# A change to a kernel

A Trainium2 kernel in raw Bass. Each change is traced through the code before it is run; then its result is given, and at the end why.

## The inputs

From the reference program:

~~~python
D_MODEL = 1024
BATCH = 1
SEQ = 256
DEPTH = 2
ROPE_THETA = 10000.0
EPS = 1e-6
LN_EPS = 1e-5
MLA_H = 8
MLA_NOPE = 64
MLA_ROPE = 32
MLA_V = 64
Q_LORA = 256
KV_LORA = 128
ATTN_BLOCK = 128
GDN_H = 4
GDN_DK = 128
GDN_DV = 128
CONV_W = 4
GDN_CHUNK = 64
ML_H = 4
ML_DK = 64
ML_DV = 128
ML_CHUNK = 64
SWA_H = 8
SWA_KV = 2
SWA_D = 64
WINDOW = 128
N_EXPERTS = 64
N_GROUPS = 8
TOPK_GROUPS = 4
TOP_K = 8
D_EXPERT = 256
D_SHARED = 256
ROUTED_SCALE = 2.5
DISPATCH_BLOCK = 128
DN_ALPHA = (2 * DEPTH) ** 0.25
DN_BETA = (8 * DEPTH) ** -0.25
EV_SIZES = (Q_LORA, KV_LORA + MLA_ROPE, GDN_H * GDN_DK, GDN_H * GDN_DK, GDN_H * GDN_DV, GDN_H, GDN_H, GDN_H * GDN_DV)
OD_SIZES = (ML_H * ML_DK, ML_H * ML_DK, ML_H * ML_DV, ML_H, ML_H, ML_H * ML_DV, SWA_H * SWA_D, SWA_KV * SWA_D, SWA_KV * SWA_D)
EV_IN = sum(EV_SIZES)
OD_IN = sum(OD_SIZES)
EV_MIX = MLA_H * MLA_V + GDN_H * GDN_DV
OD_MIX = ML_H * ML_DV + SWA_H * SWA_D
kernel_name = "hybrid_mla_gdn_mlstm_swa_moe_deepnorm"
~~~

The reference program's inputs, by name, type and shape:

~~~text
x: float32 [1, 256, 1024]
positions: int32 [1, 256]
ev_w_in: float32 [1, 1024, 2472]
mla_q_norm: float32 [1, 256]
mla_w_qb: float32 [1, 256, 768]
mla_kv_norm: float32 [1, 128]
mla_w_kvb: float32 [1, 128, 1024]
gdn_conv: float32 [1, 4, 1536]
gdn_a_log: float32 [1, 4]
gdn_dt_bias: float32 [1, 4]
gdn_norm: float32 [1, 128]
ev_w_out: float32 [1, 1024, 1024]
od_w_in: float32 [1, 1024, 2312]
mlstm_b_i: float32 [1, 4]
mlstm_b_f: float32 [1, 4]
mlstm_norm: float32 [1, 512]
swa_sinks: float32 [1, 8]
od_w_out: float32 [1, 1024, 1024]
ln1_g: float32 [2, 1024]
ln1_b: float32 [2, 1024]
router_w: float32 [2, 1024, 64]
router_b: float32 [2, 64]
moe_w_gate: float32 [2, 64, 1024, 256]
moe_w_up: float32 [2, 64, 1024, 256]
moe_w_down: float32 [2, 64, 256, 1024]
shared_w_gate: float32 [2, 1024, 256]
shared_w_up: float32 [2, 1024, 256]
shared_w_down: float32 [2, 256, 1024]
ln2_g: float32 [2, 1024]
ln2_b: float32 [2, 1024]
~~~

## The kernel

This version passes the check below. Parts that the changes do not touch are left out, as marked.

~~~python
from contextlib import ExitStack
import numpy as np
import concourse.bass as bass
from concourse import mybir
F32 = mybir.dt.float32
BF16 = mybir.dt.bfloat16
F32R = mybir.dt.float32r
I32 = mybir.dt.int32
ALU = mybir.AluOpType
ACT = mybir.ActivationFunctionType
AX = mybir.AxisListType
P = 128
D = 1024
S = 256
NT = S // P
KD = D // P
# ... lines 17 to 22 left out
FE = 256
KF = FE // P
# ... lines 25 to 28 left out
RESID_OFFSET = 221120
SHARED_OFFSET = 204736
# ... lines 31 to 49 left out
def named(**parts):
    return type("Parts", (), parts)
# ... lines 52 to 66 left out
def zeroed(nc, made):
    numbers = sorted(sem.num for sem in made.values())
    first = numbers[0]
    for i, n in enumerate(numbers):
        if i + 1 == len(numbers) or numbers[i + 1] != n + 1:
            nc.gpsimd.sem_clear(range(first, n + 1))
            first = numbers[i + 1] if i + 1 < len(numbers) else 0
# ... lines 74 to 80 left out
def over(ap, axis, n):
# ... lines 82 to 84 left out
    return v.to_broadcast(shape)
def persistent(ctx, nc):
# ... lines 87 to 89 left out
    k.x = sb("x_tokens", [P, NT, D])
# ... lines 91 to 93 left out
    k.w_down_both = sb("w_down_ring", [P, 4, KF, D])
    k.w_down = [k.w_down_both[:, i] for i in range(4)]
    k.ln = sb("ln_gain_bias", [P, 2, D])
# ... lines 97 to 117 left out
    k.over_dram = nc.dram_tensor("overflow_table", [MAX_OVER, 4], I32, kind="Internal").ap()
# ... lines 119 to 132 left out
    step = Chain(pool, s.constants)
# ... lines 134 to 138 left out
    step(nc.gpsimd.affine_select(out=k.ident[:], in_=k.ident[:], pattern=[[-1, P]],
                                 compare_op=ALU.not_equal, fill=1.0, base=0, channel_multiplier=1))
    step(nc.gpsimd.tensor_copy(k.ident_bf[:], k.ident[:]))
    step(nc.gpsimd.affine_select(out=k.before_bf[:], in_=k.ones_bf[:], pattern=[[1, P]],
                                 compare_op=ALU.is_gt, fill=0.0, base=0, channel_multiplier=-1))
    step(nc.gpsimd.affine_select(out=k.earlier8[:], in_=k.earlier8[:], pattern=[[1, GROUPS], [-1, GROUPS]],
                                 compare_op=ALU.is_gt, fill=0.0, base=0, channel_multiplier=0))
    step(nc.gpsimd.affine_select(out=k.upto[:], in_=k.ones[:], pattern=[[1, P]],
                                 compare_op=ALU.is_ge, fill=0.0, base=0, channel_multiplier=-1))
    step(nc.gpsimd.affine_select(out=k.no_later[:, P:2 * P], in_=k.no_later[:, P:2 * P], pattern=[[-1, P]],
                                 compare_op=ALU.is_ge, fill=NEG, base=0, channel_multiplier=1))
    step(nc.gpsimd.affine_select(out=k.no_later_T[:], in_=k.no_later_T[:], pattern=[[1, P]],
                                 compare_op=ALU.is_ge, fill=NEG, base=0, channel_multiplier=-1))
    step(nc.gpsimd.affine_select(out=k.off_strict[:], in_=k.off_strict[:], pattern=[[-1, P]],
                                 compare_op=ALU.is_gt, fill=-NEG, base=0, channel_multiplier=1))
    step(nc.gpsimd.affine_select(out=k.block8[:], in_=k.block8[:], pattern=[[-8, P // 8], [0, 8]],
                                 compare_op=ALU.is_ge, fill=0.0, base=0, channel_multiplier=1))
    step(nc.gpsimd.affine_select(out=k.block8[:], in_=k.block8[:], pattern=[[8, P // 8], [0, 8]],
                                 compare_op=ALU.is_ge, fill=0.0, base=7, channel_multiplier=-1))
def residual(nc, k, w, t, half):
    cols = slice(half * BANK, (half + 1) * BANK)
    return nc.vector.scalar_tensor_tensor(w.resid[:, t, cols], k.x[:, t, cols], ALPHA, k.psum[:, 2 * t + half, :],
                                          ALU.mult, ALU.add)
def statistics(nc, dve, step, w, t, half):
    return nc.vector.bn_stats(w.bn[:, t, half, :], w.resid[:, t, half * BANK:(half + 1) * BANK])
def gain_centred(nc, k, w, t, centre, op):
    return nc.vector.scalar_tensor_tensor(w.resid[:, t, :], w.resid[:, t, :], centre, k.ln[:, 0, :], op, ALU.mult)
def scale_shifted(nc, k, w, t):
    return nc.vector.scalar_tensor_tensor(k.x[:, t, :], w.resid[:, t, :], w.rstd[:, t:t + 1], k.ln[:, 1, :], ALU.mult, ALU.add)
def layer_norm_tiles(sb, resid):
    return dict(resid=resid, bn=sb("bn", [P, NT, 2, 6]), meanvar=sb("meanvar", [P, NT, 2]),
# ... lines 170 to 176 stand in the diff
            "match match_bf quad_gates slot_gates gates_read silu h up gather_a gather_b xsel_a xsel_b turned turned_sb "
            "gates matchT half_combined match_turned high_a high_b low_a low_b "
            "down_a down_b combined "
            "y_ready variance root resid1 centred1 act_ln normed stored eps")
def load_up(sp, k, d, layer, slot, pair, which, sem):
    sp.dma_start(k.w_up[slot][:].rearrange("p a k f -> p (a k f)").unsqueeze(1).unsqueeze(1),
                 d.moe_up[layer, bass.ds(pair, 1), :, bass.ds(which, 1)].rearrange("i p j n -> p i j n")).then_inc(sem, 16)
def load_down(sp, place, d, layer, pair, which, sem):
    sp.dma_start(place.rearrange("p j n -> p (j n)").unsqueeze(1).unsqueeze(1),
                 d.moe_down[layer, bass.ds(pair, 1), :, bass.ds(which, 1)].rearrange("i p j n -> p i j n")).then_inc(sem, 16)
def load_up_pair(sp, k, d, layer, par, pair, sem):
    sp.dma_start(k.w_up_both[:, 2 * par:2 * par + 2].rearrange("p e a k f -> p (e a k f)").unsqueeze(1),
                 d.moe_up[layer, bass.ds(pair, 1)].rearrange("i p j n -> p i (j n)")).then_inc(sem, 16)
def load_down_pair(sp, places, d, layer, pair, sem):
    sp.dma_start(places.rearrange("p e j n -> p (e j n)").unsqueeze(1),
                 d.moe_down[layer, bass.ds(pair, 1)].rearrange("i p j n -> p i (j n)")).then_inc(sem, 16)
def load_early_experts(sp, k, d, layer, x, places_0_1_free):
    sp.dma_start(k.router_w[:], d.router_w[layer].rearrange("(p k) e -> p k e", k=KD)).then_inc(x.router, 16)
    sp.dma_start(k.router_b[:], d.router_b[layer:layer + 1].to_broadcast([P, N_EXP])).then_inc(x.router, 16)
    for e in range(2):
        places_0_1_free(e)
        load_up(sp, k, d, layer, e, 0, e, x.gu0)
    load_down_pair(sp, k.w_down_both[:, 0:2], d, layer, 0, x.dn0)
def output_and_experts(nc, k, d, layer, x, s, border, chunks, mixer, out=None, fetch_next=None):
    end = STAGE_OFFSET
    def at(name, shape, dt, offset):
        return nc.alloc_sbuf_tensor_at(f"moe{layer}_{name}", shape, dt, offset=offset)
    def sb(name, shape, dt=F32):
# ... lines 205 to 207 left out
        assert end <= SHARED_OFFSET
        return at(name, shape, dt, place)
    w1 = named(**layer_norm_tiles(lambda n, sh: sb(f"mix_{n}", sh), at("mix_resid", [P, NT, D], F32, RESID_OFFSET)))
    w = named(**layer_norm_tiles(sb, at("resid", [P, NT, D], F32, RESID_OFFSET)))
    x_low = at("x_low", [P, NT, KD, P], F32R, RESID_OFFSET)
    x_high = sb("x_high", [P, NT, KD, P], F32R)
# ... lines 214 to 217 left out
    shared_w = at("shared_weights", [P, 2, KD, FE], F32, SHARED_OFFSET)
    high = at("out_high", [P, D], F32R, SHARED_OFFSET)
    low = at("out_low", [P, D], F32R, SHARED_OFFSET + 4 * D)
    matchT = at("matchT", [P, 4, P], F32R, SHARED_OFFSET + 8 * D)
    shared_wd = k.mixT[:].rearrange("p (j c) t -> p j (c t)", j=KF)
# ... lines 223 to 225 left out
    hT = at("hT", [P, KF * P], F32, end)
# ... lines 227 to 236 left out
    sel = sb("sel", [P, NT, N_EXP])
    sel_bf = sb("sel_bf", [P, NT, N_EXP], BF16)
    gsum = sb("gsum", [P, NT])
    ginv = sb("ginv", [P, NT])
    gate = sb("gate", [P, NT, N_EXP])
    gate_parts = sb("gate_parts", [P, NT, N_EXP, 3], BF16)
    place = sb("place", [P, NT, N_EXP])
    sh = sb("shared_h", [P, NT, FE])
    ssilu = sb("shared_silu", [P, NT, FE])
    shT = sb("shared_hT", [P, NT, KF, P])
    count = sb("expert_tokens", [MAX_OVER, NT, N_EXP])
    over1 = sb("over_32", [MAX_OVER, NT, N_EXP])
    over2 = sb("over_64", [MAX_OVER, NT, N_EXP])
    c1 = sb("extra", [MAX_OVER, N_EXP])
    c2 = sb("earlier_expert", [MAX_OVER, N_EXP])
    c3 = sb("extra_before", [MAX_OVER, N_EXP])
    table = sb("table", [MAX_OVER, 4])
    table_i = sb("table_i", [MAX_OVER, 4], I32)
    back_i = at("back_i", [P, MAX_OVER, 4], I32, SHARED_OFFSET + 15 * D)
    back = at("back", [P, MAX_OVER, 4], F32, SHARED_OFFSET + 13 * D)
# ... lines 257 to 262 stand in the diff
        return 7 if early else 6
    def filled(kk):
        return xsel[:, kk, :].rearrange("p (e t s) -> p t e s", e=8, t=NT)
    def gathered(kk):
        return k.psum[:, gather_bank[kk], :].rearrange("p (t e s) -> p t e s", t=NT, e=8)
    def up_view(slot, kk):
        return k.w_up[slot][:, :, kk, :]
    def pe_up(slots, i, taken=None):
        for kk in range(KD):
            if taken is not None and kk == KD - 2:
                nc.tensor.wait_ge(s.xsel_a, taken)
            if taken is not None and kk == KD - 1:
                nc.tensor.wait_ge(s.xsel_b, taken)
            for e in range(2):
                own = (2 * i + e) * SLOTS
                last = nc.tensor.matmul(k.psum[e * SLOTS:(e + 1) * SLOTS, 6, :], xsel[:, kk, own:own + SLOTS],
                                        up_view(slots[e], kk), start=kk == 0, stop=kk == KD - 1)
        return last
    def pe_gather(taken, matched):
        pe_wait = nc.tensor.wait_ge
        pe_wait(s.match, matched)
        for kk in range(KD):
            if kk >= 3:
                pe_wait((s.xsel_a, s.xsel_b)[(kk - 3) % 2], taken + (kk - 3) // 2 + 1)
            for t in range(NT):
                cols = slice(t * 8 * CAPACITY, (t + 1) * 8 * CAPACITY)
                for part in (x_high, x_low):
                    last = nc.tensor.matmul(k.psum[:, gather_bank[kk], cols], part[:, t, kk, :],
                                            match[:, t].rearrange("p e s -> p (e s)"), start=part is x_high, stop=part is x_low)
            last.then_inc((s.gather_a, s.gather_b)[kk % 2], 1)
    def pe_gather_two(bank):
        for c in range(4):
            for t in range(NT):
                cols = slice(c * P + t * 2 * CAPACITY, c * P + (t + 1) * 2 * CAPACITY)
                for part in (x_high, x_low):
                    last = nc.tensor.matmul(k.psum[:, bank, cols], part[:, t, 4 * (bank - 4) + c, :],
                                            match[:, t, 0:2, :].rearrange("p e s -> p (e s)"), start=part is x_high,
                                            stop=part is x_low)
        return last
    def two_filled(first):
        return [xsel[:, first:first + 4, 0:P].rearrange("p c (e t s) -> p c t e s", e=2, t=NT)[:, :, t] for t in range(NT)]
# ... lines 304 to 313 left out
    def pe_turn(early=False):
        for j in range(KF):
# ... lines 316 to 322 left out
    def pe_combine(i, step, begin=False, done=None):
# ... lines 324 to 326 left out
                    e = half if step == 0 else 1 - half
                    rows = slice((e * NT + t) * CAPACITY, (e * NT + t + 1) * CAPACITY)
                    last = nc.tensor.matmul(k.psum[:, 2 * t + half, :], matchT[rows, i, :], o[rows, half * BANK:(half + 1) * BANK],
                                            start=begin and step == 0 and o is high, stop=True, skip_group_check=True)
                    if done is not None and o is low:
                        last.then_inc(done, 1)
        return last
    def pe_down(places, half, bank):
        for j in range(KF):
            for e in range(2):
                last = nc.tensor.matmul(k.psum[e * SLOTS:(e + 1) * SLOTS, bank, :], hT[:, j * P + e * SLOTS:j * P + (e + 1) * SLOTS],
                                        places[e][:, j, half * BANK:(half + 1) * BANK],
                                        start=j == 0, stop=j == KF - 1)
        return last
    def flat(ap):
        return ap.rearrange("p a b -> p (a b)")
    gu, dn = [x.gu0, x.gu1], [x.dn0, x.dn1]
    def sync(sp):
# ... lines 345 to 372 stand in the diff
                refill_down(2 * i + par, i, par, 2 * i + par - 1)
        sp.wait_ge(s.table_back, 16)
        n_over = sp.value_load(k.over_dram[0:1, 2:3], min_val=0, max_val=MAX_OVER)
        with sp.If(n_over > 0):
            sp.wait_ge(s.combined, PAIRS)
            with sp.Fori(0, (n_over + 1) // 2) as i:
                experts = [sp.value_load(k.over_dram[bass.ds(2 * i + j, 1), 0:1], min_val=0,
                                         max_val=N_EXP - 1) for j in range(2)]
                sp.wait_ge(s.combined, i + PAIRS + 2)
                for j, e in enumerate(experts):
                    load_up(sp, k, d, layer, 2 + j, e // 2, e % 2, gu[1])
                    load_down(sp, k.w_down[2 + j], d, layer, e // 2, e % 2, gu[1])
        if fetch_next is not None:
            fetch_next(sp)
        if out is not None:
            sp.wait_ge(s.normed, 1)
            sp.dma_start(out[0:P, :], k.x[:, 0, :]).then_inc(s.stored, 16)
            sp.wait_ge(s.normed, 2)
            sp.dma_start(out[P:, 0:BANK], k.x[:, 1, 0:BANK]).then_inc(s.stored, 16)
            sp.wait_ge(s.stored, 48)
    def tensor(pe):
        mixer.tensor(pe)
        if layer:
            pe.wait_ge(border.cleared, 2)
        for t in range(NT):
            mixer.mixed_tile(pe, t)
            for half in range(2):
                output_product(nc, k, t, half, chunks, begin=False).then_inc(s.mixed, 1)
        def turn_x(t):
            pe.wait_ge(s.normed1, t + 1)
            for b in range(2):
                for c in range(4):
                    last = nc.tensor.transpose(k.psum[:, 4 + b, c * P:(c + 1) * P], k.x[:, t, 4 * b + c:D:KD], k.ident[:])
                last.then_inc(s.xT_psum, 1)
# ... lines 407 to 418 left out
        pe.wait_ge(x.router, 32)
# ... lines 420 to 432 left out
        pe.wait_ge(s.parts, NT)
# ... lines 434 to 438 left out
        def shared_down(t, half):
            for j in range(KF):
                nc.tensor.matmul(k.psum[:, 2 * t + half, :], shT[:, t, j, :], shared_wd[:, j, half * BANK:(half + 1) * BANK],
                                 start=False, stop=True, skip_group_check=True)
        def first_two_pairs():
# ... lines 444 to 449 left out
            pe_turn(early=True).then_inc(s.turned, 1)
# ... lines 451 to 455 left out
            pe.wait_ge(dn[0], 16)
            pe_down(k.w_down[0:2], 0, 4).then_inc(s.down_a, 1)
            pe_down(k.w_down[0:2], 1, 7).then_inc(s.down_b, 1)
            pe.wait_ge(s.shared_h, NT)
            pe.wait_ge(s.h, 2)
            for t in range(NT):
                for j in range(KF):
                    last = nc.tensor.transpose(k.psum[:, 6, (t * KF + j) * P:(t * KF + j + 1) * P],
# ... lines 464 to 469 left out
            pe_turn(early=True).then_inc(s.turned, 1)
# ... lines 471 to 473 left out
            pe.wait_ge(dn[1], 16)
            pe_down(k.w_down[2:4], 0, 4).then_inc(s.down_a, 1)
            pe_down(k.w_down[2:4], 1, 7).then_inc(s.down_b, 1)
            pe.wait_ge(s.shared_hT, 1)
        def pair(q, i, first=False, final=False):
            p, par = 4 * q + i, i % 2
            slots, turn = (2 * par, 2 * par + 1), 2 * q + i // 2
# ... lines 481 to 483 left out
            pe.wait_ge(gu[par], 16 * (turn + 1) + 16)
# ... lines 485 to 489 left out
            if i == 3 and not final:
                pe_gather(4 * (q + 1), q + 2)
                pe.wait_ge(s.quad_gates, q + 2)
                pe.wait_ge(s.match_bf, q + 2)
                pe.wait_ge(s.xsel_b, 4 * q + 7)
                pe_slot_gates().then_inc(s.slot_gates, 1)
            pe_combine((i - 1) % 4, 0).then_inc(s.half_combined, 1)
            pe.wait_ge(s.h, p + 1)
            pe_turn().then_inc(s.turned, 1)
            pe.wait_ge(s.half_combined, p)
            pe_combine((i - 1) % 4, 1).then_inc(s.combined, 1)
            if i == 0:
                pe_turn_match().then_inc(s.match_turned, 1)
            if first and i == 2:
                pe.wait_ge(s.shared_wd, 16)
                shared_down(0, 0)
                shared_down(0, 1)
            pe.wait_ge(s.turned_sb, p + 1)
# ... lines 508 to 516 stand in the diff
            pe_down(down_places, 0, 4).then_inc(s.down_a, 1)
            pe_down(down_places, 1, 7).then_inc(s.down_b, 1)
        first_two_pairs()
        for i in range(2, 4):
            pair(0, i, first=True)
        with pe.Fori(1, QUADS - 1) as q:
            for i in range(4):
                pair(q, i)
        for i in range(3):
            pair(QUADS - 1, i, final=True)
        pe.wait_ge(s.table_back, 16)
        n_over = pe.value_load(k.over_dram[0:1, 2:3], min_val=0, max_val=MAX_OVER)
        pair(QUADS - 1, 3, final=True)
        shared_down(1, 0)
        pe.wait_ge(s.low_a, PAIRS)
        pe.wait_ge(s.low_b, PAIRS)
        with pe.If(n_over < 1):
            pe_combine(3, 0).then_inc(s.half_combined, 1)
# ... lines 535 to 537 left out
        with pe.If(n_over > 0):
# ... lines 539 to 543 left out
            with pe.Fori(0, (n_over + 1) // 2) as i:
# ... lines 545 to 554 left out
                pe_turn_match(1).then_inc(s.turned, 1)
                pe.wait_ge(s.turned_sb, 2 * i + PAIRS + 2)
                pe_down(k.w_down[2:4], 0, 4)
                pe_down(k.w_down[2:4], 1, 7).then_inc(s.down_b, 1)
# ... lines 559 to 563 left out
    def scalar(act):
        mixer.scalar(act)
# ... lines 566 to 571 left out
        def take_xT(t):
            for b in range(2):
                act.wait_ge(s.xT_psum, 2 * t + b + 1)
                nc.scalar.copy(k.xT[:, 4 * b:4 * b + 4, t * P:(t + 1) * P],
                               k.psum[:, 4 + b, :].rearrange("p (c n) -> p c n", c=4)).then_inc(s.xT, 1)
        def high_part(t):
            act.wait_ge(s.normed1, t + 1)
            nc.scalar.copy(x_high[:, t], k.x[:, t, :].rearrange("p (c k) -> p k c", k=KD)).then_inc(s.x_high, 1)
# ... lines 580 to 603 left out
        def take_turned(p, early=False):
            act.wait_ge(s.turned, p + 1)
# ... lines 606 to 609 left out
        def take_high(p):
            act.wait_ge(s.down_a, p + 1)
            nc.scalar.copy(high[:, 0:BANK], k.psum[:, 4, :]).then_inc(s.high_a, 1)
            act.wait_ge(s.down_b, p + 1)
# ... lines 614 to 635 left out
        act.dma_start(back_i[:].rearrange("p b c -> p (b c)"),
                      k.over_dram.rearrange("b c -> (b c)").unsqueeze(0).to_broadcast([P, MAX_OVER * 4])
# ... lines 638 to 647 left out
        with act.If(n_over > 0):
            with act.Fori(0, (n_over + 1) // 2) as i:
# ... lines 650 to 655 left out
                act.wait_ge(s.turned, i + PAIRS + 1)
                nc.scalar.copy(hT[:], last_ps[:, 0:FE]).then_inc(s.turned_sb, 1)
                nc.scalar.copy(matchT[:, 0, :], k.psum[:, 5, 0:P]).then_inc(s.turned_sb, 1)
                act.wait_ge(s.down_b, i + PAIRS + 1)
                nc.scalar.copy(high[:, 0:BANK], k.psum[:, 4, :]).then_inc(s.high_a, 1)
                nc.scalar.copy(high[:, BANK:], last_ps).then_inc(s.high_a, 1)
        if layer == 0:
# ... lines 663 to 665 left out
        if out is not None:
# ... lines 667 to 670 left out
            nc.scalar.activation(w.off_mean[:], w.total[:], ACT.Copy, scale=-1.0 / D).then_inc(s.centred1, 1)
# ... lines 672 to 675 left out
            nc.scalar.activation(w.root[:, 1:2], w.squares[:], ACT.Sqrt, scale=1.0 / D, bias=w.ln_eps[:, 0:1]).then_inc(s.root, 1)
# ... lines 677 to 681 left out
    def gpsimd(pool):
        mixer.gpsimd(pool)
# ... lines 684 to 690 left out
        if layer == 0:
            border.clear_mixer()
            pool.engine_nop().then_inc(border.cleared, 1)
    def vector(dve):
        mixer.vector(dve, Chain(dve, mixer.vec))
        if layer:
            dve.wait_ge(border.cleared, 2)
        step = Chain(dve, s.dve)
# ... lines 699 to 711 left out
        def low_part(t):
            dve.wait_ge(s.x_high, t + 1)
            dve.wait_ge(s.normed1, t + 1)
            nc.vector.tensor_tensor(x_low[:, t], k.x[:, t, :].rearrange("p (c k) -> p k c", k=KD), x_high[:, t],
                                    ALU.subtract).then_inc(s.parts, 1)
# ... lines 717 to 726 left out
        dve.wait_ge(x.router, 32)
# ... lines 728 to 732 left out
        other, own = over(gscore[:], 2, GROUPS), over(gscore[:], 3, GROUPS)
        step(nc.vector.tensor_tensor(cmp_a[:], other, own, ALU.subtract))
        step(nc.vector.scalar_tensor_tensor(cmp_b[:], cmp_a[:], 0.0, over(k.earlier8[:], 1, NT), ALU.is_equal, ALU.mult))
# ... lines 736 to 739 left out
        step(nc.vector.tensor_tensor(grouped, grouped, over(cap[:], 3, GROUP), ALU.min))
# ... lines 741 to 747 left out
        def match_matrix(q):
            slot = over(over(k.slot_no[:], 1, 8), 1, NT)
            places = over(place[:, :, bass.ds(8 * q, 8)], 3, CAPACITY)
# ... lines 751 to 810 left out
                match_matrix(q + 1)
            if i == 3 and not final:
                for c in range(KD // 2):
                    take_selected(4 * (q + 1), c)
                dve.wait_ge(s.slot_gates, q + 2)
                dve.wait_ge(s.h, p + 1)
                read_slot_gates()
            take_low(p)
        gated_h(0, 0)
        shared_h(0)
        gated_h(0, 1)
        shared_h(1)
        take_low(0)
        dve.wait_ge(s.shared_hT_psum, 1)
        nc.vector.tensor_copy(shT[:].rearrange("p t j c -> p (t j c)"), k.psum[:, 6, :]).then_inc(s.shared_hT, 1)
        take_low(1)
        for i in range(2, 4):
            pair(0, i)
# ... lines 829 to 834 stand in the diff
        n_over = dve.value_load(k.over_dram[0:1, 2:3], min_val=0, max_val=MAX_OVER)
        with dve.If(n_over > 0):
            nc.vector.tensor_copy(back[:], back_i[:]).then_inc(s.gates, 1)
            dve.wait_ge(s.gates, 2)
            dve.wait_ge(s.combined, PAIRS + 1)
            slot = over(k.slot_no[:], 1, NT)
            with dve.Fori(0, (n_over + 1) // 2) as i:
                experts = [dve.value_load(k.over_dram[bass.ds(2 * i + j, 1), 0:1], min_val=0,
                                          max_val=N_EXP - 1) for j in range(2)]
                dve.wait_ge(s.combined, i + PAIRS + 2)
                for j, e in enumerate(experts):
                    nc.vector.tensor_scalar(shifted[:, :, j], place[:, :, bass.ds(e, 1)].rearrange("p t o -> p (t o)"),
                                            back[:, bass.ds(2 * i + j, 1), 1], None, ALU.subtract
                                            ).then_inc(s.match, 1)
                    dve.wait_ge(s.match, 4 * i + 2 * j + QUADS + 1)
                    nc.vector.tensor_tensor(match_bf[:, j], slot, over(shifted[:, :, j], 2, CAPACITY), ALU.is_equal)
                    nc.vector.tensor_tensor(match[:, :, j, :], slot, over(shifted[:, :, j], 2, CAPACITY),
                                            ALU.is_equal).then_inc(s.match, 1)
# ... lines 853 to 867 left out
        dve.wait_ge(s.tables, 32)
# ... lines 869 to 899 left out
        else:
            for half in range(2):
                part = slice(half * BANK, (half + 1) * BANK)
                nc.vector.scalar_tensor_tensor(k.x[:, 1, part], w.resid[:, 1, part], w.rstd[:, 1:2], k.ln[:, 1, part], ALU.mult,
# ... lines 904 to 907 left out
EVEN_SEMAPHORES = dict(
    evp="small w1 w2 vec lat_psum lat g_psum tap conv g freq angle sines",
    mla="root normed latT_psum latT q_psum kv_psum q_sb kv_sb q_ready k_ready "
        "qkT_psum qT kT scores masked max probs scaled turned pT mixed done act_ssq",
# ... lines 912 to 944 left out
def even_first_loads(sp, k, d, first):
    xT, w0 = k.xT[:].rearrange("p k t -> p (k t)"), latent_columns(k)
    for quarter, here in enumerate((first.in_0, first.in_1, first.in_2, first.in_3)):
# ... lines 948 to 952 left out
def attention_tensor(nc, pe, s, k, a, meanwhile=None):
    for t in range(NT):
# ... lines 955 to 966 left out
        for half in range(2):
# ... lines 968 to 974 left out
            last.then_inc(s.turned, 1)
# ... lines 976 to 985 left out
def attention_scalar(nc, act, s, k, a, meanwhile=None):
    for t in range(NT):
# ... lines 988 to 997 left out
        for half in range(2):
            act.wait_ge(s.turned, 2 * t + half + 1)
# ... lines 1000 to 1003 left out
def attention_vector(nc, dve, step, s, k, a, meanwhile=None):
    for t in range(NT):
        keys = (t + 1) * P
        for b in range(4):
            dve.wait_ge(s.scores, 4 * t + b + 1)
            if t:
                dve.wait_ge(s.turned, 2)
            nc.vector.tensor_tensor(a.pr[:, 2 * b:2 * b + 2, 0:keys],
                                    k.psum[:, 4 + b, :].rearrange("p (h c) -> p h c", h=2)[:, :, 0:keys],
                                    over(a.mask[:, 2 * P - keys:], 1, 2), ALU.add).then_inc(s.masked, 1)
# ... lines 1014 to 1037 left out
def rope(nc, step, tmp, first, second, out1, out2, c, sn):
    n = first.shape[1]
    t1, t2, t3, t4 = (x[:, 0:n, :] for x in tmp)
    cc, ss = over(c, 1, n), over(sn, 1, n)
    step(nc.vector.tensor_tensor(t1, first, cc, ALU.mult))
    step(nc.vector.tensor_tensor(t2, second, ss, ALU.mult))
    step(nc.vector.tensor_tensor(t3, second, cc, ALU.mult))
    step(nc.vector.tensor_tensor(t4, first, ss, ALU.mult))
# ... lines 1046 to 1067 left out
def even_mixer(nc, k, d, e, first, x, border, s, m, g):
# ... lines 1069 to 1073 left out
    def again(name, shape, offset):
        return nc.alloc_sbuf_tensor_at(f"even_{name}", shape, F32, offset=offset)
# ... lines 1076 to 1113 left out
    mqT = again("qT", [MLA_QK, MLA_H, S], at_raw)
    wide = again("wide", [P, NT, C], at_pT)
    q, kk_ = again("q", [P, NT, C], at_raw), again("k", [P, NT, C], at_raw + 4 * NT * C)
    v, kb = again("gv", [P, NT, C], at_kT), again("kb", [P, NT, C], at_kT + 4 * NT * C)
    A, B, Z = (again(n, [P, NT, C], at_qk + 4 * NT * C * i) for i, n in enumerate(("ma", "mb", "mz")))
    Cm = again("mc", [P, NT, C], at_v)
    D_tb, Dn_b = again("decay_t_block", [P, NT, C], at_pT), again("decay_n_block", [P, NT, C], at_pT + 4 * NT * C)
    qg1, kg0 = again("qg1", [P, C], at_latT), again("kg0", [P, C], at_acc)
    kbg1, qgT1 = again("kbg1", [P, C], at_v_raw), again("qgT1", [P, H, GD], at_v_raw + 4 * C)
    st = again("state", [P, C], at_tmp)
# ... lines 1124 to 1142 left out
    per_head = lambda ap: over(ap, 2, GD)
    V_STAGES, A_STAGES = (1, 2, 3, 4, 5, 6, 7, 8), (1, 2, 4, 5, 6, 7, 9)
    def reached(stages, n, t):
        return NT * sum(1 for y in stages if y < n) + t + 1
    def sync(sp):
        even_first_loads(sp, k, d, first)
        sp.dma_start(e.cols[:], d.even_cols).then_inc(s.small, 16)
        sp.dma_start(pos_i[:], d.positions_by_tile).then_inc(s.small, 16)
        sp.dma_start(e.a_log[:], d.gdn_a_log.to_broadcast([P, GH])).then_inc(k.s_gdn_w, 16)
        sp.dma_start(e.dt_bias[:], d.gdn_dt_bias.to_broadcast([P, GH])).then_inc(k.s_gdn_w, 16)
        for i, sem in enumerate((s.w1, s.w2, k.s_gv_w)):
            sp.dma_start(slot(1 + i), d.ev_columns[i]).then_inc(sem, 16)
        sp.dma_start(wq, d.mla_w_qb[0].rearrange("(c p) n -> p c n", p=P)).then_inc(k.s_mla_w, 16)
        sp.dma_start(wkv, d.mla_w_kvb[0]).then_inc(k.s_mla_w, 16)
        sp.wait_ge(s.lat_psum, NT)
        sp.dma_start(slot(0), d.ev_columns[3]).then_inc(k.s_z_w, 16)
        sp.dma_start(k.x[:], d.x.rearrange("b (t p) n -> p (b t) n", p=P)).then_inc(first.x, 16)
        sp.dma_start(e.o_gain[:], d.gdn_norm.to_broadcast([P, GD])).then_inc(k.s_gain, 16)
        for i, src in enumerate((d.ln1_g, d.ln1_b)):
            sp.dma_start(k.ln[:, i, :], src[0:1].to_broadcast([P, D])).then_inc(k.s_out_w, 16)
        for half, (used, n) in enumerate(((s.g_psum, QK_CHUNKS), (s.g_psum, G_CHUNKS))):
# ... lines 1164 to 1169 stand in the diff
            for kk in rows:
                last = nc.tensor.matmul(k.psum[:, 5 + t, 0:EV_LAT + 2 * GH], k.xT[:, kk, t * P:(t + 1) * P],
                                        w0[:, kk, :], start=kk == 0, stop=kk == KD - 1)
            return last
        for quarter, here in enumerate((first.in_0, first.in_1, first.in_2)):
            pe.wait_ge(here, 32)
            for t in range(NT):
                latents(t, range(2 * quarter, 2 * quarter + 2))
        pe.wait_ge(first.in_3, 32)
        for t in range(NT):
            latents(t, range(KD - 2, KD)).then_inc(s.lat_psum, 1)
        pe.wait_ge(border.constants, CONSTANT_STEPS)
        def summed_gates():
            pe.wait_ge(g.gates, 1)
            for t in range(NT):
                nc.tensor.matmul(k.psum[:, 7, t * H:(t + 1) * H], k.upto[:], w.g[:, t, :], start=True, stop=True)
                last = nc.tensor.matmul(k.psum[:, 7, (NT + t) * H:(NT + t + 1) * H], k.ones[:], w.g[:, t, :],
                                        start=True, stop=True)
# ... lines 1188 to 1218 left out
        for t in range(NT):
# ... lines 1220 to 1229 left out
            last.then_inc(m.kv_psum, 1)
# ... lines 1231 to 1318 left out
        def turn(t, b, src):
            for h in range(H):
                cols = slice(h * P, (h + 1) * P)
                nc.tensor.transpose(k.psum[:, 4 * t + b, cols], src[:, t, cols], k.ident[:])
        def product(n, t):
# ... lines 1324 to 1331 left out
            if n == 4:
                turn(t, 1, Z)
# ... lines 1334 to 1401 left out
    def scalar(act):
# ... lines 1403 to 1428 left out
        def take_latents(t):
# ... lines 1430 to 1433 left out
            act.wait_ge(m.kv_psum, t + 1)
# ... lines 1435 to 1527 left out
    def gpsimd(pool):
# ... lines 1529 to 1536 left out
        nc.gpsimd.tensor_copy(wide[:].rearrange("p t (h c) -> p (t h) c", h=H),
                              over(w.g.rearrange("p t h -> p (t h)"), 2, GD)).then_inc(g.wide, 1)
        pool.wait_ge(g.decay, 2 + 2 * NT)
        pool.wait_ge(m.done, 4)
        for t in range(NT):
            nc.gpsimd.tensor_tensor(heads(D_tb[:, t, :]), heads(D_t[:, t, :]), over(blk[:], 1, H), ALU.mult).then_inc(g.masks, 1)
            nc.gpsimd.tensor_tensor(heads(Dn_b[:, t, :]), heads(Dn[:, t, :]), over(k.block8[:], 1, H), ALU.mult).then_inc(g.masks, 1)
# ... lines 1544 to 1553 left out
    def vector(dve, step):
# ... lines 1555 to 1575 left out
        step(nc.vector.tensor_tensor(w.x, decay, over(e.dt_bias[:], 1, NT), ALU.add))
# ... lines 1577 to 1619 left out
        for t in range(NT):
            step(nc.vector.tensor_copy(kc[:, t, :, MLA_N:], over(krot[:, t, :], 1, MH)))
# ... lines 1622 to 1658 left out
        one = over(k.ident[:], 1, H)
# ... lines 1660 to 1670 left out
        def evict(n, t):
# ... lines 1672 to 1675 left out
            elif n in (1, 5):
# ... lines 1677 to 1695 left out
        for t in range(NT):
# ... lines 1697 to 1704 left out
            step(nc.vector.tensor_tensor(heads(o[:, t, :]), heads(o[:, t, :]), over(e.o_gain[:], 1, H), ALU.mult))
            step(nc.vector.tensor_tensor(o[:, t, :], o[:, t, :], e.z[:, t, :], ALU.mult))
            nc.vector.engine_nop().then_inc(g.on, 1)
        dve.wait_ge(first.x, 16)
    return named(sync=sync, tensor=tensor, mixed_tile=mixed_tile, scalar=scalar, gpsimd=gpsimd, vector=vector, vec=s.vec,
                 over=lambda sp: sp.wait_ge(g.onT, NT))
# ... lines 1711 to 1737 left out
ODD_SEMAPHORES = dict(
    odp="bias sq_w qk_w kv_w v_w o_w out_w small zeros mask xT_psum xT skv_psum skv sq_psum sq roped mq_psum mk_psum mqT mkT "
        "gates_psum gates_read vec vec_gates act_gates",
    win="v_psum v o_psum o qT_psum kT_psum qT kT scores masked max sunk sink_exp probs scaled turned pT mixed done",
    mem="rows wide_psum cols_psum cols floor qk_psum exps_in exps pairs out_psum num ssq root normed turned mixed")
def odd_mixer(nc, k, d, x, moe, border, p, w, m):
# ... lines 1744 to 1748 left out
    def again(name, shape, offset):
        return nc.alloc_sbuf_tensor_at(f"odd_{name}", shape, F32, offset=offset)
# ... lines 1751 to 1756 left out
    gate_o = take("gate_o", [P, NT, C])
    m_gain = take("m_gain", [P, C])
    rows = {n: take(n, [LH, S]) for n in ("decay", "rest", "stab")}
    sq = take("sq", [P, NT, WH, WD])
    sv = take("sv", [P, NT, WKV, WD])
    sinks = take("sinks", [P, WH])
    nat_gates = take("gates", [P, NT, 2 * LH])
    mx, nb, den, dinv, sunk = (take(n, [P, WH]) for n in ("max", "negmax", "den", "dinv", "sunk"))
    cols = take("cols", [P, 2 * NT, H])
    floor, m_den, m_rden, ssq, root = (take(n, [P, NT, H]) for n in ("floor", "m_den", "m_rden", "ssq", "root"))
    at_gates = end
    raw_i, raw_f, lp, run, off = (take(n, [LH, S]) for n in ("raw_i", "raw_f", "lp", "run", "none"))
    g = named(**{n: take(n, [LH, S])[:] for n in ("mag", "t", "u", "d", "tiny", "log")})
    assert end <= SHARED_OFFSET - 8 * KF * D
    sel = again("head_rows", [H, H, P], at_gates)
    ex = again("exps", [P, H, S + P], at_gates + 4 * C)
    pT = again("pT", [P, 2, 2, WH // 2 * P], SHARED_OFFSET)
    tmp = [again(f"tmp{i}", [P, WH, WD // 2], SHARED_OFFSET + 4 * WH * WD // 2 * i) for i in range(4)]
# ... lines 1775 to 1780 stand in the diff
    group = WH // WKV
    a = named(pr=pr, pT=pT, mx=mx, nb=nb, den=den, dinv=dinv, sunk=sunk, scale=float(WD ** -0.5), mask=window, sinks=sinks, chunk=4,
              qT=lambda h, t: qT[:, h // 2, t * P:(t + 1) * P],
              kT=lambda h, keys: kT[:, h // group, h % 2, 0:keys],
              v=lambda h, kt: sv[:, kt, h // group, :])
    win = d.od_w_in[0].rearrange("(p k) n -> p k n", k=KD)
    kv_w = k.w_down_both[:, 0:2].rearrange("p e j n -> p (e j n)").rearrange("p (k n) -> p k n", k=KD)
    KV, KVG = 2 * WKV * WD, 2 * WKV * WD + 2 * LH
    heads = lambda ap: ap.rearrange("p (h c) -> p h c", h=H)
    bank = lambda b: k.psum[:, b, :]
    wide = lambda h: k.psum[:, 4 + h // 2, (h % 2) * S:(h % 2 + 1) * S]
    pair_bank = (7, 6, 1, 3)
    kv_bank, sq_bank = (6, 0), (7, 1)
    def first_loads(sp):
        sp.wait_ge(border.cleared, 1)
        for i, src in enumerate((d.mlstm_b_i, d.mlstm_b_f)):
            sp.dma_start(k.gate_bias[:, i:i + 1], src.rearrange("o h -> h o")).then_inc(p.bias, 16)
        sp.wait_ge(moe.up, PAIRS - 1)
        sp.dma_start(columns_of(k, 1), win[:, :, OD_SQ:OD_SK]).then_inc(p.sq_w, 16)
        sp.dma_start(columns_of(k, 0), win[:, :, 0:OD_V]).then_inc(p.qk_w, 16)
        sp.wait_ge(moe.down_b, PAIRS - 1)
        sp.dma_start(kv_w[:, :, 0:KV], win[:, :, OD_SK:OD_END]).then_inc(p.kv_w, 16)
        sp.dma_start(kv_w[:, :, KV:KVG], win[:, :, OD_GATES:OD_O]).then_inc(p.kv_w, 16)
    def sync(sp):
        sp.wait_ge(moe.y_ready, 2 * NT)
        sp.dma_start(columns_of(k, 2), win[:, :, OD_V:OD_GATES]).then_inc(p.v_w, 16)
        sp.dma_start(columns_of(k, 3), win[:, :, OD_O:OD_SQ]).then_inc(p.o_w, 16)
        sp.wait_ge(moe.normed, NT)
        sp.dma_start(m_gain[:], d.mlstm_norm.to_broadcast([P, C])).then_inc(p.small, 16)
        sp.dma_start(sinks[:], d.swa_sinks.to_broadcast([P, WH])).then_inc(p.small, 16)
        for i, src in enumerate((d.ln1_g, d.ln1_b)):
            sp.dma_start(k.ln[:, i, :], src[1:2].to_broadcast([P, D])).then_inc(p.out_w, 16)
        sp.wait_ge(border.cleared, 2)
        sp.wait_ge(p.sq_psum, NT)
        load_early_experts(sp, k, d, 1, x, lambda e: sp.wait_ge(p.mk_psum, 1))
        for half, used in enumerate((w.v_psum, w.o_psum)):
# ... lines 1817 to 1822 stand in the diff
            pe.wait_ge(moe.normed, t + 1)
            for b in range(2):
                for c in range(4):
                    last = nc.tensor.transpose(k.psum[:, 4 + b, c * P:(c + 1) * P], k.x[:, t, 4 * b + c:D:KD], k.ident[:])
                last.then_inc(p.xT_psum, 1)
        def tokens(t, weights, place):
            for kk in range(KD):
                last = nc.tensor.matmul(place, k.xT[:, kk, t * P:(t + 1) * P], weights[:, kk, :], start=kk == 0, stop=kk == KD - 1)
            return last
        def channels(i, b):
            for c in range(2):
                for kk in range(KD):
                    last = nc.tensor.matmul(k.psum[:, b, c * S:(c + 1) * S], columns_of(k, 0)[:, kk, i * OD_K + c * P:i * OD_K + (c + 1) * P],
                                            k.xT[:, kk, :], start=kk == 0, stop=kk == KD - 1)
            return last
        turn_x(0)
        pe.wait_ge(p.kv_w, 32)
        for t in range(NT):
# ... lines 1841 to 1868 left out
        def meanwhile(t):
# ... lines 1870 to 1875 left out
            else:
# ... lines 1877 to 1882 left out
                for i, r in enumerate(("rest", "stab")):
# ... lines 1884 to 1901 left out
        for t in range(NT):
            for h in range(H):
                place = k.psum[:, 4 + 2 * t + h // 2, (h % 2) * (LV + 1):(h % 2 + 1) * (LV + 1)]
                for kt in range(t + 1):
                    first = S if kt else t * P
                    last = nc.tensor.matmul(place, weights[:, h, first:first + P], v1[:, kt, h, :], start=kt == 0, stop=kt == t)
# ... lines 1908 to 1910 left out
    def mixed_tile(pe, t):
        def turned(u):
# ... lines 1913 to 1916 left out
            last.then_inc(m.turned, 1)
        if t == 0:
            turned(0)
            output_product(nc, k, 1, 1, WINDOWED, begin=True)
            turned(1)
        pe.wait_ge(m.mixed, t + 1)
    def scalar(act):
        def take_xT(t):
            for b in range(2):
                act.wait_ge(p.xT_psum, 2 * t + b + 1)
# ... lines 1927 to 1979 left out
        for t in range(NT):
            act.wait_ge(m.turned, t + 1)
# ... lines 1982 to 1998 left out
    def vector(dve, step):
# ... lines 2000 to 2023 left out
        def meanwhile(t):
            if t == 0:
# ... lines 2026 to 2030 left out
                step(nc.vector.tensor_copy(sel[:], over(k.ident[0:H, 0:H], 2, P)))
# ... lines 2032 to 2049 left out
            dve.wait_ge(m.qk_psum, h + 1)
            nc.vector.tensor_tensor(weights[:, h, :], ex[:, h, :], k.psum[:, pair_bank[h], 0:S + P], ALU.mult).then_inc(m.pairs, 1)
        dve.wait_ge(m.floor, 1)
        def sums(t):
            dve.wait_ge(m.num, 2 * t + 2)
            step(nc.vector.scalar_tensor_tensor(m_den[:, t, :], num[:, t, :, LV], -1.0, num[:, t, :, LV], ALU.mult, ALU.max))
            step(nc.vector.tensor_tensor(m_den[:, t, :], m_den[:, t, :], floor[:, t, :], ALU.max))
            step(nc.vector.reciprocal(m_rden[:, t, :], m_den[:, t, :]))
            step(nc.vector.tensor_tensor(heads(o[:, t, :]), num[:, t, :, 0:LV], over(m_rden[:, t, :], 2, LV), ALU.mult))
            step(nc.vector.tensor_tensor(squares[:, t, :], o[:, t, :], o[:, t, :], ALU.mult))
            nc.vector.tensor_reduce(ssq[:, t, :], heads(squares[:, t, :]), AX.X, ALU.add).then_inc(m.ssq, 1)
        def gated(t):
            dve.wait_ge(m.root, t + 1)
            step(nc.vector.reciprocal(root[:, t, :], root[:, t, :]))
            step(nc.vector.tensor_tensor(heads(o[:, t, :]), heads(o[:, t, :]), over(root[:, t, :], 2, LV), ALU.mult))
            nc.vector.tensor_tensor(o[:, t, :], o[:, t, :], gate_o[:, t, :], ALU.mult).then_inc(m.normed, 1)
        sums(0)
        sums(1)
        gated(0)
        gated(1)
    return named(sync=sync, tensor=tensor, mixed_tile=mixed_tile, scalar=scalar, gpsimd=gpsimd, vector=vector, vec=p.vec,
                 first_loads=first_loads, over=lambda sp: sp.wait_ge(m.turned, NT))
def decoder_trunk(nc, d):
    with ExitStack() as ctx:
        k = persistent(ctx, nc)
        border = semaphores(ctx, nc, "border", "cleared zeros constants")
        made_mixer, made_experts = allocated(nc, EVEN_SEMAPHORES), allocated(nc, EXPERT_SEMAPHORES)
        border.clear_mixer, border.clear_experts = (lambda: zeroed(nc, made_mixer)), (lambda: zeroed(nc, made_experts))
        x, moe = semaphore_groups(made_experts, EXPERT_SEMAPHORES)
        *even, first = semaphore_groups(made_mixer, EVEN_SEMAPHORES)
        odd = semaphore_groups(renamed(made_mixer, ODD_SEMAPHORES), ODD_SEMAPHORES)
        e = even_shared(ctx, nc, k, first)
        even_part = even_mixer(nc, k, d, e, first, x, border, *even)
        odd_part = odd_mixer(nc, k, d, x, moe, border, *odd)
        layers = (output_and_experts(nc, k, d, 0, x, moe, border, DELTA, even_part, fetch_next=odd_part.first_loads),
                  output_and_experts(nc, k, d, 1, x, moe, border, MEMORY, odd_part, out=d.out[0]))
        border.last_root = lambda act: layers[0].last_root(act, 1)
        with nc.Block(no_gpsimd_drain=True) as block:
            @block.sync
            def _(sp):
                for layer in layers:
                    layer.sync(sp)
            @block.tensor
            def _(pe):
                for layer in layers:
                    layer.tensor(pe)
            @block.scalar
            def _(act):
                for layer in layers:
                    layer.scalar(act)
            @block.gpsimd
            def _(pool):
                constants_gpsimd(nc, k, border, pool)
                for layer in layers:
                    layer.gpsimd(pool)
            @block.vector
            def _(dve):
                constants_vector(nc, k, border)
                for layer in layers:
                    layer.vector(dve)
# ... lines 2110 to 2112 left out
INPUTS = ("x", "positions", "ev_w_in", "mla_q_norm", "mla_w_qb", "mla_kv_norm", "mla_w_kvb", "gdn_conv", "gdn_a_log",
          "gdn_dt_bias", "gdn_norm", "ev_w_out", "od_w_in", "mlstm_b_i", "mlstm_b_f", "mlstm_norm", "swa_sinks", "od_w_out",
          "ln1_g", "ln1_b", "router_w", "router_b", "moe_w_gate", "moe_w_up", "moe_w_down", "shared_w_gate", "shared_w_up",
          "shared_w_down", "ln2_g", "ln2_b")
# ... lines 2117 to 2119 left out
def laid_out(inputs):
# ... lines 2121 to 2131 left out
    layers, experts = arrays["moe_w_gate"].shape[:2]
    rows = lambda name, *lead: arrays[name].reshape(*lead, P, KD * FE)
    arrays["moe_up"] = np.stack([rows("moe_w_gate", layers, experts), rows("moe_w_up", layers, experts)], axis=3)
    arrays["moe_up"] = arrays["moe_up"].reshape(layers, experts, P, 2 * KD * FE)
    arrays["moe_down"] = arrays["moe_w_down"].reshape(layers, experts, KF, P, D).transpose(0, 1, 3, 2, 4)
    arrays["moe_down"] = arrays["moe_down"].reshape(layers, experts, P, KF * D)
    arrays["shared_up"] = np.stack([rows("shared_w_gate", layers), rows("shared_w_up", layers)], axis=2)
    arrays["shared_up"] = arrays["shared_up"].reshape(layers, P, 2 * KD * FE)
    arrays["shared_down"] = arrays["shared_w_down"].reshape(layers, KF, P, D).transpose(0, 2, 1, 3).reshape(layers, P, KF * D)
    arrays["moe_up"] = arrays["moe_up"].reshape(layers, experts // 2, 2, P, 2 * KD * FE).transpose(0, 1, 3, 2, 4)
    arrays["moe_down"] = arrays["moe_down"].reshape(layers, experts // 2, 2, P, KF * D).transpose(0, 1, 3, 2, 4)
    return {name: np.ascontiguousarray(arrays[name]) for name in LAID_OUT}
def kernel(**inputs):
# ... lines 2145 to 2151 left out
    d.out = nc.dram_tensor("out_x", [1, S, D], F32, kind="ExternalOutput").ap()
# ... lines 2153 to 2155 left out
~~~

## The check

Each version is built for the chip and then run in the instruction-level simulator with its race detector on. The run must end, and the outputs must be finite and agree with the reference within bounds. A version can fail by a data race, a semaphore race, a deadlock, NaN or inf, wrong values, a read of memory that it has not written, or a refusal by the build. The simulator fills memory that was never written with NaN and refuses most reads of bytes that still belong to an earlier tile.

## Change 1, to the kernel above

~~~diff
--- before.py
+++ after.py
@@ -170,7 +170,7 @@
                 root=sb("root", [P, NT]), rstd=sb("rstd", [P, NT]), ln_eps=sb("ln_eps", [P, 1]), early=sb("early", [P, 1]),
                 total=sb("total", [P, 1]), off_mean=sb("off_mean", [P, 1]), squares=sb("squares", [P, 1]))
 EXPERT_SEMAPHORES = dict(
-    experts="router gu0 gu1 dn0 dn1 dn_extra",
+    experts="router gu0 gu1 dn0 dn1 dn_extra dn_gain dn_tokens",
     moe="mixed variance1 root1 normed1 tables shared_w shared_wd xT_psum xT dve x_high parts logits scores selected places "
             "table_sb table_dram "
             "table_back shared_up shared_h shared_silu shared_hT_psum shared_hT "
@@ -257,6 +257,7 @@
     shifted = at("shifted", [P, NT, 2], F32, SHARED_OFFSET + 14 * D)
     extra_down_both = at("w_down_extra", [P, 2, KF, D], F32, SHARED_OFFSET - 2 * 4 * KF * D)
     extra_down = [extra_down_both[:, i] for i in range(2)]
+    third_down = [k.ln[:], k.x[:]]
     up_ps, last_ps = k.psum[:, 6, :], k.psum[:, 7, :]
     gather_bank = (4, 5, 7, 4, 5, 7, 4, 5)
     def turn_bank(early):
@@ -345,28 +346,32 @@
         mixer.sync(sp)
         mixer.over(sp)
         sp.dma_start(shared_w[:].rearrange("p a k f -> p (a k f)"), d.shared_up[layer]).then_inc(s.shared_w, 16)
-        load_down_pair(sp, k.w_down_both[:, 2:4], d, layer, 1, dn[1])
         for e in range(2, 4):
             sp.wait_ge(s.mixed, 1 + e)
             load_up(sp, k, d, layer, e, 1, e - 2, gu[1])
         sp.dma_start(k.mixT[:].rearrange("p k t -> p (k t)"), d.shared_down[layer]).then_inc(s.shared_wd, 16)
+        if layer == 0:
+            load_down_pair(sp, extra_down_both[:], d, layer, 2, x.dn_extra)
         sp.wait_ge(s.normed1, NT)
-        for i, src in enumerate((d.ln2_g, d.ln2_b)):
-            sp.dma_start(k.ln[:, i, :], src[layer:layer + 1].to_broadcast([P, D])).then_inc(s.tables, 16)
+        load_down(sp, third_down[0], d, layer, 3, 0, x.dn_gain)
+        sp.wait_ge(s.xT_psum, 2 * NT)
+        sp.wait_ge(s.parts, NT)
+        load_down(sp, third_down[1], d, layer, 3, 1, x.dn_tokens)
         def refill_up(p, i, par):
             sp.wait_ge(s.up, p - 1)
             load_up_pair(sp, k, d, layer, par, 2 * i + par, gu[par])
-        load_down_pair(sp, extra_down_both[:], d, layer, 2, x.dn_extra)
         def refill_down(p, i, par, freed):
             sp.wait_ge(s.down_b, freed)
             load_down_pair(sp, k.w_down_both[:, 2 * par:2 * par + 2], d, layer, 2 * i + par, dn[par])
         refill_up(2, 1, 0)
         refill_up(3, 1, 1)
-        refill_down(3, 1, 1, 2)
+        refill_down(4, 2, 0, 1)
+        refill_down(5, 2, 1, 2)
         refill_up(4, 2, 0)
-        refill_down(4, 2, 0, 1)
         refill_up(5, 2, 1)
-        refill_down(5, 2, 1, 4)
+        sp.wait_ge(s.down_b, 4)
+        for i, src in enumerate((d.ln2_g, d.ln2_b)):
+            sp.dma_start(k.ln[:, i, :], src[layer:layer + 1].to_broadcast([P, D])).then_inc(s.tables, 16)
         with sp.Fori(3, PAIRS // 2) as i:
             for par in range(2):
                 refill_up(2 * i + par, i, par)
@@ -508,9 +513,13 @@
             if first and i == 2:
                 down_places = extra_down
                 pe.wait_ge(x.dn_extra, 16)
+            elif first:
+                down_places = third_down
+                pe.wait_ge(x.dn_gain, 16)
+                pe.wait_ge(x.dn_tokens, 16)
             else:
                 down_places = [k.w_down[slot] for slot in slots]
-                pe.wait_ge(dn[par], 16 * (turn + 1) if par else 16 * turn)
+                pe.wait_ge(dn[par], 16 * turn)
             if i == 3 and not final:
                 pe.wait_ge(s.xsel_a, 4 * q + 8)
                 pe.wait_ge(s.gates_read, q + 2)
@@ -829,6 +838,9 @@
         with dve.Fori(1, QUADS - 1) as q:
             for i in range(4):
                 pair(q, i)
+        dve.wait_ge(s.down_b, 4)
+        for t in range(NT):
+            step(nc.vector.tensor_tensor(k.x[:, t, :].rearrange("p (c k) -> p k c", k=KD), x_high[:, t], x_low[:, t], ALU.add))
         for i in range(4):
             pair(QUADS - 1, i, final=True)
         dve.wait_ge(s.table_back, 16)
@@ -1164,6 +1176,8 @@
             sp.wait_ge(used, n)
             sp.dma_start(slot(2 + half), d.ev_out[half]).then_inc(k.s_out_w, 16)
         load_early_experts(sp, k, d, 0, x, lambda i: sp.wait_ge(g.z_psum, NT))
+        sp.wait_ge(m.kv_psum, NT)
+        load_down_pair(sp, k.w_down_both[:, 2:4], d, 0, 1, x.dn1)
     def tensor(pe):
         w0 = latent_columns(k).rearrange("p (k n) -> p k n", k=KD)
         def latents(t, rows):
@@ -1775,6 +1789,7 @@
     sk_raw = again("sk_raw", [P, NT, WKV, WD], SHARED_OFFSET + 8 * WH * WD)
     num = again("num", [P, NT, H, LV + 1], SHARED_OFFSET)
     at_qk = SHARED_OFFSET + 16 * C
+    extra_down = again("w_down_extra", [P, 2, KF, D], SHARED_OFFSET - 8 * KF * D)
     qT, kT = again("qT", [P, WH // 2, S], at_qk), again("kT", [P, WKV, 2, S], at_qk + 8 * C)
     o, squares = again("out", [P, NT, C], at_qk), again("squares", [P, NT, C], at_qk + 8 * C)
     pr, weights = again("pr", [P, WH, S], RESID_OFFSET), again("weights", [P, H, S + P], RESID_OFFSET)
@@ -1817,6 +1832,8 @@
             sp.wait_ge(used, NT)
             sp.dma_start(columns_of(k, 2 + half),
                          d.od_w_out[0][:, half * BANK:(half + 1) * BANK].rearrange("(c p) n -> p c n", p=P)).then_inc(p.out_w, 16)
+        load_down_pair(sp, k.w_down_both[:, 2:4], d, 1, 1, x.dn1)
+        load_down_pair(sp, extra_down[:], d, 1, 2, x.dn_extra)
     def tensor(pe):
         pe.wait_ge(border.cleared, 1)
         def turn_x(t):
~~~

### Trace

Step 1. The hunks in order.
- EXPERT_SEMAPHORES gains `dn_gain` and `dn_tokens`.
- `third_down = [k.ln[:], k.x[:]]` names two persistent tiles as places for down weights.
- MoE `sync`: the pair 1 load leaves. The `dn_extra` load moves earlier and becomes layer 0 only. Pair 3 goes to `k.ln` and `k.x`. The ln2 load moves behind `down_b` 4, and refills 4 and 5 are re-ordered.
- PE `pair`: pair 3 reads `third_down`; the ring wait becomes `16 * turn`.
- DVE: `k.x` is rebuilt from `x_high + x_low` before the last quad.
- Even `sync`: pair 1 goes into `w_down_both[:, 2:4]` after `m.kv_psum`.
- Odd mixer: a new tile `extra_down`, and loads of pairs 1 and 2 for layer 1.

Step 2. Shapes of the new places. `k.x` is [128, 2, 1024] and `k.ln` is [P, 2, D]; `w_down[slot]` is [P, KF=2, D]. `load_down` rearranges "p j n", which both fit, and `pe_down` indexes `places[e][:, j, ...]` with j below 2. `sb("x_tokens", [P, NT, D])`, `sb("ln_gain_bias", ...)` and `w_down_ring` name no dtype, so all three share one. The arguments `3, 0` and `3, 1` select experts 6 and 7 of pair 3, and `pe_down` puts e=0 and e=1 in the same order. Legal.

Step 3. Ring counts on `dn`. dn0: pair 0 from `load_early_experts` gives 16, `refill_down(4, 2, 0, 1)` gives 32, p=6 gives 48. PE at q=1, i=0 has turn 2 and waits 32; at p=6, turn 3, 48. dn1: pair 1 gives 16, `refill_down(5, 2, 1, 2)` 32, p=7 48; PE at p=5 waits 16*2=32, at p=7 48. The last pair, p=31 with turn 15, waits 240: loads for p=1, 5, 7, ..., 31 number 15, and 15*16=240. Exact. Two DMAs never share a dn semaphore in flight: the load for p=4 is issued after `down_b` 1, when pair 0's load was already consumed.

Step 4. Are the freed places right? Places 0:2 are last read by pair 0 before p=4, and `down_b` 1 marks that. Places 2:4 are last read by pair 1, since pair 3 no longer uses them; `down_b` 2 marks that. In the loop p=6 waits 5 (pair 4) and p=7 waits 6 (pair 5). The Trainium skill's TensorE page says matmuls complete in program order, so the increment on the last matmul covers both halves.

Step 5. Can SP block itself? Its order is: up 2, up 3, down 4 (`down_b` 1), down 5 (`down_b` 2), up 4 (`up` 3), up 5 (`up` 4), `down_b` 4, ln2, then up 6 (`up` 5). Pairs 2 and 3 need gu for p=2 and 3 (issued), `dn_extra` (issued) and `dn_gain`, `dn_tokens` (issued). So `down_b` reaches 4 without any load behind the wait. Pairs 4 and 5 already have up and down loads issued. No cycle.

Step 6. Overwriting `k.ln`. Its printed readers ahead of this load are `gain_centred` and `scale_shifted`; the load follows `sp.wait_ge(s.normed1, NT)`. The line that increments normed1 is left out, but passing code loaded ln2 into the same tile behind that same wait. The ln2 load follows `down_b` 4, so pair 3's reads of `k.ln` are over. DVE still has `dve.wait_ge(s.tables, 32)` before the final norm, and the two DMAs sum to 32.

Step 7. Overwriting `k.x`. Readers after normed1: PE `turn_x`, which increments xT_psum twice per t, 4 in all, and SP waits 2*NT=4; ACT `high_part`; DVE `low_part`, whose reading instruction increments `parts`. `low_part` waits `s.x_high, t + 1`, so parts at 2 implies both ACT reads ended. Whether left-out lines also increment `parts` cannot be seen; PE waits the same `s.parts, NT`, which fits low_part alone. All readers are covered.

Step 8. Who needs the tokens afterwards? `residual` reads `k.x` at the end. The gathers read `x_high` and `x_low`, not `k.x`. The rebuild: `x_low[:, t]` was `x - x_high` in the "p (c k) -> p k c" layout, and the new output uses the same view, so element order agrees. Both inputs begin at partition 0, so the two-input quadrant hazard is absent. Is `x_low` still alive, sharing RESID_OFFSET with `resid`? The overflow gather still reads it after the last quad, and `resid` is written only later, first by `residual`. F32R rounding leaves only the rounding of a small remainder, far inside a sensible bound.

Step 9. Order of the rebuild. `dve.wait_ge(s.down_b, 4)` follows pair 3's reads, which followed `dn_tokens`, so the DMA write precedes the rebuild. `step(...)` receives an already emitted instruction, so its chain can only wait afterwards; the body of Chain is left out. The two extra counts stay inside that chain. `residual` on the same engine comes after those waits, the DVE read-after-write warning being the reason they matter.

Step 10. Even mixer: `w_down[2:4]` loaded after `m.kv_psum` NT. `wq` (2*768 words) and `wkv` (1024 words) would fit in its 4096 words; their placement is left out. PE runs in order, and the last kv increment closes earlier products; whether q precedes kv there cannot be read. SP has issued every mixer load before this wait, so no hang arises.

Step 11. Layer 0 `dn_extra`: issued after `s.mixed` 4, when all output products are done and mixer scratch is consumed. MoE tiles live before normed1 include the mix statistics, allocated first from STAGE_OFFSET, so the earlier load likely meets no other printed tile.

Step 12. Layer 1 loads. The tile sits at 204736 - 16384 = 188352, the same bytes as `moe1_w_down_extra`. `assert end <= SHARED_OFFSET - 8 * KF * D` keeps every `take` below it. `sel` and `ex` run to at_gates + 2048 + 6144 = at_gates + 8192, inside the 11264 bytes of gate tiles; the other printed `again` tiles start at SHARED_OFFSET or above. A few `take` calls are left out. `kv_w` uses only places 0:2. The loads follow `border.cleared` 2 and `moe.normed`, so layer 0's reads and the expert clear are past; the new semaphores belong to `made_experts` and are cleared too. PE's `dn[1], 16` and `dn_extra, 16` then each have exactly one load.

Step 13. Weighing. No printed line yields a fault. The riskiest new access is the DMA of expert 7 into `k.x`; it is closed by `sp.wait_ge(s.parts, NT)` together with `xT_psum`, and the restoration by `dve.wait_ge(s.down_b, 4)`. What remains open is left-out placement in the two mixers, where a data race would be met first. The forecast is a pass.

Verdict before the run: it passes the check (chance of passing: 83 in 100).

### Result

The version read memory that it had not written, or went out of bounds.

~~~text
RuntimeError: Attempt to read data for sbuf tensor moe1_w_down_extra_296 (id: 285) accessed memory that's potentially conflicting with
  - odd_w_down_extra_158 (line 1764, 
~~~

## Trying a fix

The message refuses a read through `moe1_w_down_extra_296` (id 285) of bytes conflicting with `odd_w_down_extra_158`. Line 1764 belongs to the odd tile; by the diff's line counts it is the return of the odd mixer's `again`. The message is cut after it. Both tiles start at 204736 - 16384 = 188352. The change's line `load_down_pair(sp, extra_down[:], d, 1, 2, x.dn_extra)` writes through the odd tile, while layer 1's MoE load is skipped, so its own tile is never written. At pair 2, PE waits `x.dn_extra` and reads that unwritten tile. Step 12 saw the equal bytes but not the ownership. Writer and reader need one handle. Passing the mixer's tile to layer 1 keeps the early load; the other moved loads already share handles.

~~~diff
--- before.py
+++ after.py
@@ -256,5 +256,5 @@
     back = at("back", [P, MAX_OVER, 4], F32, SHARED_OFFSET + 13 * D)
     shifted = at("shifted", [P, NT, 2], F32, SHARED_OFFSET + 14 * D)
-    extra_down_both = at("w_down_extra", [P, 2, KF, D], F32, SHARED_OFFSET - 2 * 4 * KF * D)
+    extra_down_both = mixer.extra_down if layer else at("w_down_extra", [P, 2, KF, D], F32, SHARED_OFFSET - 2 * 4 * KF * D)
     extra_down = [extra_down_both[:, i] for i in range(2)]
     third_down = [k.ln[:], k.x[:]]
@@ -2086,5 +2086,5 @@
         gated(1)
     return named(sync=sync, tensor=tensor, mixed_tile=mixed_tile, scalar=scalar, gpsimd=gpsimd, vector=vector, vec=p.vec,
-                 first_loads=first_loads, over=lambda sp: sp.wait_ge(m.turned, NT))
+                 first_loads=first_loads, extra_down=extra_down, over=lambda sp: sp.wait_ge(m.turned, NT))
 def decoder_trunk(nc, d):
     with ExitStack() as ctx:
~~~

Layer 1's load and pair 2's matmuls now name one tile of the same shape, dtype and offset, so the bytes read belong to the tile written. Layer 0 keeps its own tile, and `odd_part` exists before layer 1 is built. No count or space total moves. The risk left is a second fault hidden behind the stop: a left-out odd tile overlapping these bytes, or a race around `k.x`. The printed lines show neither, so a pass is likely. Chance of passing: 82 in 100.

The patched version passed the check.

The passing run confirms that one handle for write and read satisfies the check; the patched version was not run on a chip. The patch only quiets the check: the same DMA fills the same bytes behind the same semaphore as before. It gives up nothing, adds no order, and keeps the early load. Its two hunks need each other and were tested together. No other printed place shows the same slip.

## Why change 1 failed

The rule comes from the check: most reads through one tensor are refused while their bytes belong to another tensor that wrote them, whatever the semaphore says. Before the change layer 1 wrote and read through `extra_down_both`, one handle.

A chip has only addresses: by the code the DMA fills the very bytes PE reads, in the same shape and F32, behind the full count of 16. So only the checker objects.

The trace in hindsight. Step 12 went wrong: it treated equal bytes as proof that the read was served, and assumed without checking that ownership follows addresses. The printed lines show two names, `extra_down[:]` of the odd mixer for the write and `extra_down_both[:, i]` of `output_and_experts` for the read.

Step 13 repeated the error by ranking the DMA into `k.x` as riskiest; that access goes through a single handle. Its sentence "No printed line yields a fault" was false, since the write, the read and `if layer == 0:` are all printed, and the fault did not lie in left-out placement.

One smaller slip, not the cause: step 11 concluded that the earlier load "meets no other printed tile" without adding up any offsets. The patched version keeps that load and passes.

To carry over. When a load moves into another function that allocates its own tensor over the same bytes, check that the later read uses the handle that was written; equal offset and shape, and a correct semaphore, do not satisfy a checker that tracks ownership by tensor.
